# A change to a kernel

A Trainium2 kernel in raw Bass. Each change is traced through the code before it is run; then its result is given, and at the end why.

## The inputs

From the reference program:

~~~python
D_MODEL = 1024
BATCH = 1
SEQ = 512
DEPTH = 1
CHUNK = 64
N_MIXERS = 2
N_GDN_LAYERS = (DEPTH + N_MIXERS - 1) // N_MIXERS
N_SB_LAYERS = DEPTH // N_MIXERS
GDN_HEAD_DIM = 128
GDN_QK_HEADS = D_MODEL // GDN_HEAD_DIM
GDN_V_HEADS = 2 * GDN_QK_HEADS
GDN_KEY_DIM = GDN_QK_HEADS * GDN_HEAD_DIM
GDN_VAL_DIM = GDN_V_HEADS * GDN_HEAD_DIM
GDN_CONV_DIM = 2 * GDN_KEY_DIM + GDN_VAL_DIM
GDN_IN_DIM = GDN_CONV_DIM + GDN_VAL_DIM + 2 * GDN_V_HEADS
CONV_WIDTH = 4
SB_HEAD_DIM = 64
SB_HEADS = D_MODEL // SB_HEAD_DIM
Q_BLOCK = 128
FFN_HIDDEN = -(-(8 * D_MODEL) // (3 * 256)) * 256
EPS = 1e-6
kernel_name = "hybrid_gdn_stickbreaking_trunk"
_drawn_inputs = setup_inputs
def setup_inputs(seed: int = 0) -> dict:
    key = jax.random.key(seed)
    ks = jax.random.split(key, 20)
    nrm = jax.random.normal
    f32 = jnp.float32
    x = nrm(ks[0], (BATCH, SEQ, D_MODEL), f32)
    gdn_w_in = nrm(ks[1], (N_GDN_LAYERS, D_MODEL, GDN_IN_DIM), f32) * D_MODEL ** -0.5
    gdn_conv_w = nrm(ks[2], (N_GDN_LAYERS, GDN_CONV_DIM, CONV_WIDTH), f32) * CONV_WIDTH ** -0.5
    gdn_a_log = jnp.log(jax.random.uniform(ks[3], (N_GDN_LAYERS, GDN_V_HEADS), f32, 1.0, 16.0))
    dt = jnp.exp(jax.random.uniform(ks[4], (N_GDN_LAYERS, GDN_V_HEADS), f32,
                                    math.log(1e-3), math.log(1e-1)))
    gdn_dt_bias = dt + jnp.log(-jnp.expm1(-dt))
    gdn_norm_w = 1.0 + 0.02 * nrm(ks[5], (N_GDN_LAYERS, GDN_HEAD_DIM), f32)
    gdn_w_out = nrm(ks[6], (N_GDN_LAYERS, GDN_VAL_DIM, D_MODEL), f32) * GDN_VAL_DIM ** -0.5
    sb_w_qkv = nrm(ks[7], (N_SB_LAYERS, D_MODEL, 3 * D_MODEL), f32) * D_MODEL ** -0.5
    sb_w_o = nrm(ks[8], (N_SB_LAYERS, D_MODEL, D_MODEL), f32) * D_MODEL ** -0.5
    mix_norm_w = 1.0 + 0.02 * nrm(ks[9], (DEPTH, D_MODEL), f32)
    ffn_norm_w = 1.0 + 0.02 * nrm(ks[10], (DEPTH, D_MODEL), f32)
    ffn_w_gate = nrm(ks[11], (DEPTH, D_MODEL, FFN_HIDDEN), f32) * D_MODEL ** -0.5
    ffn_w_up = nrm(ks[12], (DEPTH, D_MODEL, FFN_HIDDEN), f32) * D_MODEL ** -0.5
    ffn_w_down = nrm(ks[13], (DEPTH, FFN_HIDDEN, D_MODEL), f32) * FFN_HIDDEN ** -0.5
    final_norm_w = 1.0 + 0.02 * nrm(ks[14], (D_MODEL,), f32)
    return {"x": x, "gdn_w_in": gdn_w_in, "gdn_conv_w": gdn_conv_w, "gdn_a_log": gdn_a_log,
            "gdn_dt_bias": gdn_dt_bias, "gdn_norm_w": gdn_norm_w, "gdn_w_out": gdn_w_out,
            "sb_w_qkv": sb_w_qkv, "sb_w_o": sb_w_o, "mix_norm_w": mix_norm_w,
            "ffn_norm_w": ffn_norm_w, "ffn_w_gate": ffn_w_gate, "ffn_w_up": ffn_w_up,
            "ffn_w_down": ffn_w_down, "final_norm_w": final_norm_w}
def setup_inputs(seed=0):
    import zlib
    import numpy as np
    out = dict(_drawn_inputs(seed))
    spreads = {}
    factors = {'gdn_norm_w': 4.45, 'mix_norm_w': 2.993, 'ffn_norm_w': 4.415, 'final_norm_w': 2.871}
    for name, (base, spread) in spreads.items():
        noise = np.random.default_rng([zlib.crc32(name.encode()), seed]).standard_normal(out[name].shape)
        drawn = base * np.exp(spread * noise) if base else spread * noise
        out[name] = __import__('jax').numpy.asarray(drawn.astype(out[name].dtype))
    for name, factor in factors.items():
        out[name] = (out[name] * factor).astype(out[name].dtype)
    return out
~~~

## The kernel

This version passes the check below. Parts that the changes do not touch are left out, as marked.

~~~python
from contextlib import ExitStack
import numpy as np
import concourse.bass as bass
from concourse import mybir
F32 = mybir.dt.float32
F32R = mybir.dt.float32r
ALU = mybir.AluOpType
ACT = mybir.ActivationFunctionType
P = 128
D = 1024
T = 512
NT = T // P
KD = D // P
HEADS = 16
GROUPS = HEADS // 2
CONV = 4
PADC = CONV - 1
FFN = 2816
KF = FFN // P
EPS = 1e-6
CONV_DIM = 4096
VAL = 2048
KO = VAL // P
LEVELS = (1, 2, 3, 4, 5, 6, 7)
IDENT, INCL, STRICT, PAIR = range(4)
LEVEL0 = 4
NCONST = LEVEL0 + len(LEVELS)
K_G, K_GC, K_NEG_EGC, K_DEC, K_EGL, K_BETA = range(6)
HALF = 4
RING = 4
SLOT_K = 6
UNITS_GROUP = 12
U_OUT = GROUPS * UNITS_GROUP
U_FFN = U_OUT + 4 * KD
U_DOWN = U_FFN + 4 * KF
DOWN_K = (6, 6, 5, 5)
Z_SLICES, QKV_SLICES = 16, 32
FILL = {"y0": 3, "y1": 0}
for _l in LEVELS:
    FILL[f"p{_l}"] = 1
    FILL[f"x{_l}"] = 1
FILL["p1"] = 2
FILL.update({"t": 4, "r": 5, "f": 4})
for _t in range(NT):
    FILL[f"z{_t}"] = 1
    FILL[f"s{_t}"] = 1
FILL.update({"kn": 4, "kk": 0, "end": 48})
FILL_LAST = {"y0": 8, "y1": 2}
for _l in LEVELS:
    FILL_LAST[f"p{_l}"] = 2 if _l > 3 else 0
    FILL_LAST[f"x{_l}"] = 2 if _l > 3 else _l // 3
FILL_LAST["p1"] = 6
FILL_LAST.update({"t": 0, "r": 1, "f": 1, "z0": 1, "s0": 1, "z1": 1, "s1": 1, "z2": 1, "s2": 0, "z3": 0, "s3": 0,
                  "kn": 3, "end": 21})
EXTRA_ROUND = {1: ((), ()), 2: ((0,), (0, 1)), 3: ((1,), (2, 3)), 4: ((2,), (4, 5)), 5: ((), (6, 7, 8, 9)),
               6: ((3,), (10, 11)), 7: ((4,), (12, 13))}
V_SILU_LEVEL = 5
NLE_SET = "natural_log_exp_and_others"
def shape_constants():
    i = np.arange(P)
    row, col = i[:, None], i[None, :]
    eye = (row == col).astype(np.float32)
    tabs = [eye, (row <= col).astype(np.float32), (row < col).astype(np.float32),
            eye - ((col == row + 1) & (row % 2 == 0)).astype(np.float32)]
    for lv in LEVELS:
        b = 1 << (lv - 1)
        off = (row // (2 * b) == col // (2 * b)) & ((row // b) % 2 == 1) & ((col // b) % 2 == 0)
        tabs.append(eye - off.astype(np.float32))
    return np.ascontiguousarray(np.stack(tabs, 1).astype(np.float32).reshape(P, NCONST * P))
def build(nc, x, w_in, conv_w, a_log, dt_bias, norm_w, w_out, mix_w, ffn_w, w_gate, w_up, w_down,
          fin_w, consts, out):
    with ExitStack() as ctx:
        def sem(name):
            return ctx.enter_context(nc.semaphore(name))
        place = [nc.sbuf_base + (-nc.sbuf_base) % 32]
        def sb(name, shape, dt=F32, at=None):
            size = 4
            for n in shape[1:]:
                size *= n
            where = place[0] if at is None else at
            if at is None:
                place[0] += -(-size // 32) * 32
            return nc.alloc_sbuf_tensor_at(name, shape, dt, offset=where)
        cst = sb("cst", [P, NCONST, P])
# ... lines 85 to 89 left out
        B_ZERO, B_EPS, B_ONE, B_QEPS = range(4)
# ... lines 91 to 110 left out
        x_at = place[0]
# ... lines 112 to 114 left out
        d_at = place[0]
        yr = sb("yr", [P, 2, NT, 2, P], F32R)
        dmat = sb("dmat", [P, 2, NT, P], at=d_at)
        dcmat = sb("dcmat", [P, 2, NT, P])
        p_at = place[0]
        pmat = sb("pmat", [P, 2, NT, P], F32R)
        fmat = sb("fmat", [P, 2, NT, P], F32R, at=p_at)
        qhat = sb("qhat", [P, 2, NT, P])
        attn = sb("attn", [P, 2, NT, P])
        kdec = sb("kdec", [P, 2, NT, P])
        qk, ktok = attn[:, 1, :, :], kdec[:, 1, :, :]
        qsq = sb("qsq", [P, T])
        ksq = sb("ksq", [P, NT, P])
        ksum = sb("ksum", [P, NT])
        rbuf = sb("rbuf", [P, 2, P])
        zbuf = sb("zbuf", [P, 2, P])
        state = sb("state", [P, 2, P])
        gates = sb("gates", [P, 6, HEADS, NT])
        gg = sb("gg", [P, 6, 2, NT])
        cwg = sb("cwg", [P, 4, CONV])
        s1 = sb("s1", [P, NT])
        rc = sb("rc", [P, NT])
        nk = sb("nk", [P, NT])
        cc = sb("cc", [P, 2, NT])
        cd = sb("cd", [P, 2, NT])
        ost_at = place[0]
        ost = sb("ost", [P, HEADS, T])
        xt_at = place[0]
        xt = sb("xt", [P, KD, T])
        assert place[0] <= nc.sbuf_usable_end, place[0]
        xs = sb("xs", [P, NT, D], at=work)
        xn = sb("xn", [P, NT, D], at=work + 16384)
        ss = sb("ss", [P, NT], at=work + 32768)
# ... lines 148 to 151 left out
        ba_hi = sb("ba_hi", [P, KD, P], F32R)
        ba_lo = sb("ba_lo", [P, KD, P], F32R)
        bat = sb("bat", [P, T])
        vrow = sb("vrow", [3 * KD + 1, P])
        alog = sb("alog", [P, HEADS])
        dtb = sb("dtb", [P, HEADS])
        ealog = sb("ealog", [P, HEADS])
        bt = sb("bt", [P, NT, HEADS])
        yt = sb("yt", [P, NT, HEADS])
        ab = sb("ab", [P, NT, HEADS])
        sp_ = sb("sp_", [P, NT, HEADS])
        gl_gc = sb("gl_gc", [P, HEADS * NT])
        o_hi = sb("o_hi", [P, KO, T], F32R, at=base)
        o_lo = sb("o_lo", [P, KO, T], F32R, at=ost_at)
        place[0] = base
        act_lo = sb("act_lo", [P, KF, T], F32R)
        h2_at = place[0]
        h2_hi = sb("h2_hi", [P, KD, T], F32R)
        h2_lo = sb("h2_lo", [P, KD, T], F32R)
        sq = sb("sq", [P, 4, T], at=place[0])
        act_hi = sb("act_hi", [P, KF, T], F32R)
        tmp = sb("tmp", [P, 2, T])
        rstd2 = sb("rstd2", [P, T])
        rstd3 = sb("rstd3", [P, NT])
        assert place[0] <= xt_at and base + 32768 <= h2_at
        yw = sb("yw", [P, 2, T], at=h2_at)
        ytok = sb("ytok", [P, NT, D], at=h2_at + 16384)
        bank = [ctx.enter_context(nc.psum_tensor(f"bank{i}", [P, T], F32)) for i in range(8)]
        b4 = [b[:, :].rearrange("p (t i) -> p t i", i=P) for b in bank]
        ident = cst[:, IDENT, :]
        def over_tiles(table):
            return cst[:, table, :].unsqueeze(1).to_broadcast([P, NT, P])
        def per_token(col, n=NT):
            return col.unsqueeze(2).to_broadcast([P, n, P])
# ... lines 186 to 210 left out
        vec_done = sem("vec_done")
        xt_in_bank = sem("xt_in_bank")
        xt_copied = sem("xt_copied")
        h_in_bank = sem("h_in_bank")
        h_hi_ready = sem("h_hi_ready")
        h_lo_ready = sem("h_lo_ready")
        ba_in_bank = sem("ba_in_bank")
        bat_copied = sem("bat_copied")
        ba_turned = sem("ba_turned")
        gate_act = sem("gate_act")
        gate_dve = sem("gate_dve")
        sums_in_bank = sem("sums_in_bank")
        bc_done = sem("bc_done")
        kk_done = sem("kk_done")
        kt_done = sem("kt_done")
        vt_done = sem("vt_done")
        p_done = sem("p_done")
        yr_done = sem("yr_done")
        xt_done = sem("xt_done")
        res_done = sem("res_done")
        yf_done = sem("yf_done")
        ks_done = sem("ks_done")
        z_done = sem("z_done")
        o_done = sem("o_done")
        sn_done = sem("sn_done")
# ... lines 236 to 303 left out
        yt_copied = sem("yt_copied")
        y_done = [sem(f"y_done{t}") for t in range(NT)]
        win = w_in.rearrange("(k p) n -> p k n", p=P)
        wov = w_out.rearrange("(k p) n -> p k n", p=P)
        wgv = w_gate.rearrange("(k p) n -> p k n", p=P)
        wuv = w_up.rearrange("(k p) n -> p k n", p=P)
        wdv = w_down.rearrange("(k p) n -> p k n", p=P)
        cwv = conv_w.rearrange("(n p) j -> p n j", p=P)
        nl = len(LEVELS)
        OUT_BANK = (6, 7, 0, 1, 6, 7, 6, 7)
        def out_source(p):
            if p < 12:
                tile, q = p // 3, p % 3
            elif p < 16:
                tile, q = p - 12, 3
            else:
                tile, q = p // 4, p % 4
            return tile, wout_raw[tile % 4][:, HALF * q:HALF * q + HALF, :], 16 * (tile // 4 + 1)
        def slices_before(fill, step):
            n = 0
            for name in fill:
                n += fill[name]
                if name == step:
                    break
            return n
        block = ctx.enter_context(nc.Block())
        @block.sync
        def _(sp):
            for t in range(NT):
                sp.dma_start(xs[:, t, :], x[t * P:(t + 1) * P, :]).then_inc(x_in[t], 16)
            sp.dma_start(ident, consts[:, IDENT * P:(IDENT + 1) * P]).then_inc(ident_in, 16)
            sp.dma_start(ba_raw[:, :, :], win[:, :, CONV_DIM + VAL + 32 - P:CONV_DIM + VAL + 32]).then_inc(ba_in, 16)
            def load_group(g, reuse):
                c = g * P
                if reuse:
                    sp.wait_ge(lo_ready, g * UNITS_GROUP - 8)
                sp.dma_start(wraw[0][:, :, 0:P], win[:, :, bass.ds(c, P)]).then_inc(w1_in[0], 16)
                sp.dma_start(wraw[0][:, :, P:2 * P], win[:, :, bass.ds(c + D, P)]).then_inc(w1_in[0], 16)
                if reuse:
                    sp.wait_ge(lo_ready, g * UNITS_GROUP - 4)
                sp.dma_start(wraw[1][:, :, :], win[:, :, bass.ds(c * 2 + 2 * D, 2 * P)]).then_inc(w1_in[1], 16)
                if reuse:
                    sp.wait_ge(lo_ready, g * UNITS_GROUP)
                sp.dma_start(wraw[2][:, :, :], win[:, :, bass.ds(c * 2 + CONV_DIM, 2 * P)]).then_inc(w1_in[2], 16)
            load_group(0, False)
            with sp.Fori(1, GROUPS) as g:
# ... lines 350 to 354 left out
            for c in range(4, KD):
                sp.wait_ge(lo_ready, U_OUT + 12 + (c - 3))
                sp.dma_start(wout_raw[c - 4][:, :, :], wov[:, :, c * P:(c + 1) * P]).then_inc(wo_in[c - 4], 16)
            def load_pair(j, half, gate_free, up_free):
                sp.wait_ge(lo_ready, gate_free)
                sp.dma_start(wraw[2 * half][:, :, :], wgv[:, :, bass.ds(j * 2 * P, 2 * P)]).then_inc(wf_in[2 * half], 16)
                sp.wait_ge(lo_ready, up_free)
                sp.dma_start(wraw[2 * half + 1][:, :, :], wuv[:, :, bass.ds(j * 2 * P, 2 * P)]).then_inc(wf_in[2 * half + 1], 16)
            load_pair(0, 0, U_OUT + 20, U_OUT + 24)
            load_pair(1, 1, U_OUT + 28, U_OUT + 32)
# ... lines 365 to 372 left out
            with sp.Fori(1, KD // 2) as i:
                for s in range(2):
                    sp.wait_ge(lo_ready, i * 8 + (U_DOWN - 8 + 4 * (s + 1)))
                    sp.dma_start(wdown_raw[s][:, :, :], wdv[:, :, bass.ds(i * 2 * P + s * P, P)]).then_inc(wd_in[s], 16)
            for t in range(NT):
                sp.wait_ge(y_done[t], 2)
# ... lines 379 to 381 left out
        def _(pool):
# ... lines 383 to 386 left out
            nc.gpsimd.tensor_tensor(ba_lo[:, :, :], ba_raw[:, :, :], ba_hi[:, :, :].bitcast(F32),
                                    ALU.subtract).then_inc(ba_ready, 1)
            def lo(n, slot, src):
                pool.wait_ge(hi_ready, n + 1)
                nc.gpsimd.tensor_tensor(wlo[slot][:, 0:src.shape[1], :], src, whi[slot][:, 0:src.shape[1], :].bitcast(F32),
                                        ALU.subtract).then_inc(lo_ready, 1)
            def group(g, first):
                for u in range(6):
# ... lines 395 to 403 left out
                            pool.wait_ge(units_used, n - (RING - 1))
                        if not first:
                            pool.sem_inc(slot_free, 1)
                        nc.gpsimd.tensor_copy(whi[m % RING][:, 0:HALF, :], src).then_inc(hi_ready, 1)
                        lo(n, m % RING, src)
            group(0, True)
            with pool.Fori(1, GROUPS) as g:
                group(g, False)
            def o_lo_of(k):
                pool.wait_ge(o_hi_ready, k + 1)
                nc.gpsimd.tensor_tensor(o_lo[:, k, :], ost[:, k, :], o_hi[:, k, :].bitcast(F32),
                                        ALU.subtract).then_inc(o_lo_ready, 1)
            heads_at = {0: range(0, 4), 1: range(4, 8), 2: range(8, 12), 5: range(12, 14), 11: range(14, 16)}
            for p in range(4 * KD):
                lo(U_OUT + p, p % RING, out_source(p)[1])
                for k in heads_at.get(p, ()):
                    o_lo_of(k)
            def pair(n0, half):
                for m in range(8):
                    up, f, hf = (m // 2) % 2, m // 4, m % 2
                    lo(n0 + m, m % RING, wraw[2 * half + up][:, HALF * hf:HALF * hf + HALF, f * P:(f + 1) * P])
            with pool.Fori(0, 5) as i:
                pair(i * 16 + U_FFN, 0)
                pair(i * 16 + (U_FFN + 8), 1)
            pair(U_FFN + 80, 0)
# ... lines 429 to 434 left out
        def _(pe):
            pe.wait_ge(ident_in, 16)
            pe.wait_ge(vec_in, 64)
            nv = 3 * KD + 1
            nc.tensor.transpose(bank[7][:, 0:nv], vrow[:, :], cst[0:nv, IDENT, 0:nv]).then_inc(vec_in_bank, 1)
            pe.wait_ge(xn_ready, NT)
            for k in range(KD):
# ... lines 442 to 454 left out
            def yr_bank(a, t):
                return bank[2 + 2 * a + t // 2][:, :].rearrange("p (t k i) -> p t k i", k=2, i=P)[:, t % 2, :, :]
            def unit(dst, slot, kk, rhs_hi, rhs_lo, k0, first, last):
                for k in range(kk):
                    for n, (w, r) in enumerate(((wlo, rhs_hi), (whi, rhs_lo), (whi, rhs_hi))):
                        mm = nc.tensor.matmul(dst, w[slot][:, k, :], r[:, k0 + k, :],
                                              start=(first and k == 0 and n == 0),
                                              stop=(last and k == kk - 1 and n == 2))
                mm.then_inc(units_used, 1)
            def project(g, n, start=False):
                u, k, m = n // KD, n % KD, n // HALF
                if k == 0:
                    if u < 2 and not start:
                        pe.wait_ge(zsilu_done, g * 2 - (1 - u))
                    elif u == 1:
                        pe.wait_ge(bat_copied, 1)
                    elif u >= 2:
                        pe.wait_ge(evac_done, g * 4 + (u - 1))
                if k % HALF == 0:
                    pe.wait_ge(lo_ready, g * UNITS_GROUP + (m + 1))
                for j, (w, r) in enumerate(((wlo, h_hi), (whi, h_lo), (whi, h_hi))):
                    mm = nc.tensor.matmul(bank[6 + u % 2][:, :], w[m % RING][:, k % HALF, :], r[:, k, :],
                                          start=(k == 0 and j == 0), stop=(k == KD - 1 and j == 2))
                if k % HALF == HALF - 1:
                    mm.then_inc(units_used, 1)
            def out_slice(m):
                p = m // HALF
                tile, q = p // 3, p % 3
                k = HALF * q + m % HALF
                if m % HALF == 0:
                    pe.wait_ge(lo_ready, U_OUT + p + 1)
                if tile == 0:
                    pe.wait_ge(o_lo_ready, k + 1)
                for j, (w, r) in enumerate(((wlo, o_hi), (whi, o_lo), (whi, o_hi))):
                    mm = nc.tensor.matmul(bank[OUT_BANK[tile]][:, :], w[p % RING][:, m % HALF, :], r[:, k, :],
                                          start=(k == 0 and j == 0), stop=False)
                if m % HALF == HALF - 1:
                    mm.then_inc(units_used, 1)
            for n in range(KD):
                project(0, n, True)
            pe.wait_ge(bat_copied, 1)
            for t in range(NT):
                mm = nc.tensor.transpose(b4[4][:, t, :], bat[:, t * P:(t + 1) * P], ident)
            mm.then_inc(ba_turned, 1)
            for k in range(KD):
                pe.wait_ge(x_in[k % NT], 16)
                if k >= 4:
                    pe.wait_ge(xt_copied, k - 3)
                for t in range(NT):
                    mm = nc.tensor.transpose(b4[k % 4][:, t, :], xs[:, t, k * P:(k + 1) * P], ident)
                mm.then_inc(xt_in_bank, 1)
                if k >= 2:
                    project(0, KD + k - 2, True)
            for n in range(KD + 6, 2 * KD):
                project(0, n, True)
            pe.wait_ge(ones_set, 1)
            pe.wait_ge(const_in, 16)
            pe.wait_ge(gate_dve, 6)
            gall = gates[:, K_G, :, :].rearrange("p h t -> p (h t)")
            nc.tensor.matmul(bank[5][:, 0:HEADS * NT], cst[:, INCL, :], gall, start=True, stop=True)
            nc.tensor.matmul(bank[5][:, HEADS * NT:2 * HEADS * NT], ones[:, :], gall,
                             start=True, stop=True).then_inc(sums_in_bank, 1)
            def gc_rows(g):
                pe.wait_ge(gg_done, g + 1)
                for a in range(2):
                    for t in range(NT):
                        mm = nc.tensor.matmul(b4[a][:, t, :], gg[:, K_G, a, t:t + 1].to_broadcast([P, P]),
                                              cst[:, INCL, :], start=True, stop=True)
                    mm.then_inc(bc_done, 1)
            def turn_keys(g):
                pe.wait_ge(silu_done, g * 2 + 1)
                for t in range(NT):
                    mm = nc.tensor.transpose(b4[3][:, t, :], kq[:, t, 0, :], ident)
                mm.then_inc(kt_done, 1)
            def key_products(g):
                pe.wait_ge(silu_done, g * 2 + 2)
                pe.wait_ge(egrow_done, g * 2 + 2)
                for t in range(NT):
                    mm = nc.tensor.matmul(bank[t // 2][:, (t % 2) * 256:(t % 2) * 256 + 256],
                                          kq[:, t, 0, :], kq[:, t, :, :].rearrange("p a i -> p (a i)"),
                                          start=True, stop=True)
                mm.then_inc(kk_done, 1)
            for n in range(2 * KD, 3 * KD):
                project(0, n)
            gc_rows(0)
            for n in range(3 * KD, QKV_SLICES):
                project(0, n)
            turn_keys(0)
            key_products(0)
            def delta_rule(g, last):
                plan = FILL_LAST if last else FILL
                issued = [0]
                def fill(step):
                    for _ in range(plan[step]):
                        n = issued[0]
                        if n < Z_SLICES:
                            project(g, QKV_SLICES + n)
                        elif last and n < Z_SLICES + 48:
                            out_slice(n - Z_SLICES)
                        elif n < Z_SLICES + QKV_SLICES:
                            project(g + 1, n - Z_SLICES)
                        issued[0] += 1
# ... lines 557 to 668 left out
            def square_sum(c):
                pe.wait_ge(x1sq_done, c + 1)
                nc.tensor.matmul(bank[5][:, :], ones[:, :], sq[:, c % 4, :],
                                 start=(c == 0), stop=(c == KD - 1)).then_inc(x1ss_done, 1)
# ... lines 673 to 687 left out
            def ffn_tile(n0, up, f, par, free, first_pass=False):
                if free:
                    pe.wait_ge(prod_done if up else gs_done, f - 1)
                for hf in range(2):
                    pe.wait_ge(lo_ready, n0 + (hf + 1))
                    if first_pass and hf == 1:
                        pe.wait_ge(h2_lo_ready, KD)
                    elif first_pass:
                        pe.wait_ge(h2_lo_ready, KD // 2)
                    unit(bank[2 * up + par][:, :], 2 * up + hf, HALF, h2_hi, h2_lo, HALF * hf, hf == 0, hf == 1)
            def ffn_pair(n0, f0, free):
                for f in range(2):
                    for up in range(2):
                        ffn_tile(n0 + (4 * f + 2 * up), up, f0 + f, f, free)
# ... lines 702 to 715 left out
            def down_tile(n0, c, s, free, first=False):
                if free:
                    pe.wait_ge(x2_done, c - 1)
                k0 = 0
                for q in range(4):
                    pe.wait_ge(lo_ready, n0 + (q + 1))
                    if first:
                        pe.wait_ge(act_lo_ready, k0 + DOWN_K[q])
                    unit(bank[6 + s][:, :], q, DOWN_K[q], act_hi, act_lo, k0, q == 0, q == 3)
                    k0 += DOWN_K[q]
            def finish_tile(c, s):
                pe.wait_ge(x2sq_done, c + 1)
                for t in range(NT):
                    mm = nc.tensor.matmul(bank[5][:, t:t + 1], tmp[:, s, t * P:(t + 1) * P], ones[:, 0:1],
                                          start=False, stop=False, skip_group_check=True)
                mm.then_inc(x2ss_done, 1)
                pe.wait_ge(yw_done, c + 1)
                for t in range(NT):
                    dst = bank[t][:, (c % 4) * P:(c % 4 + 1) * P]
                    mm = nc.tensor.transpose(dst, yw[:, s, t * P:(t + 1) * P], ident)
                mm.then_inc(yt_in_bank, 1)
# ... lines 737 to 746 left out
        def _(act):
            for n, vec in enumerate((mix_w, ffn_w, fin_w)):
                act.dma_start(vrow[n * KD:(n + 1) * KD, :], vec.rearrange("(k p) -> k p", p=P)).then_inc(vec_in, 16)
            act.dma_start(vrow[3 * KD:3 * KD + 1, :], norm_w.unsqueeze(0)).then_inc(vec_in, 16)
            act.dma_start(alog[:, :], a_log.unsqueeze(0).to_broadcast([P, HEADS])).then_inc(small_in, 16)
            act.dma_start(dtb[:, :], dt_bias.unsqueeze(0).to_broadcast([P, HEADS])).then_inc(small_in, 16)
            for u, first in enumerate((0, KD)):
                act.dma_start(cw[:, :, u, :], cwv[:, first:first + KD, :]).then_inc(small_in, 16)
            for u in range(2):
                act.dma_start(cw[:, :, 2 + u, :],
                              cwv[:, 2 * KD:4 * KD, :].rearrange("p (g u) j -> p g u j", u=2)[:, :, u, :]
                              ).then_inc(small_in, 16)
            act.dma_start(cst[:, 1:, :].rearrange("p a b -> p (a b)"), consts[:, P:]).then_inc(const_in, 16)
            act.preload_act_table_set(NLE_SET)
            for t in range(NT):
# ... lines 762 to 768 left out
            act.wait_ge(vec_in_bank, 1)
            nc.scalar.copy(vcol[:, :], bank[7][:, 0:3 * KD + 1]).then_inc(vec_done, 1)
            act.wait_ge(ba_in, 16)
            nc.scalar.copy(ba_hi[:, :, :], ba_raw[:, :, :]).then_inc(ba_hi_ready, 1)
            act.wait_ge(vec_done, 1)
            for k in range(KD):
# ... lines 775 to 778 left out
            act.wait_ge(ba_in_bank, 1)
            nc.scalar.copy(bat[:, :], bank[7][:, :]).then_inc(bat_copied, 1)
            act.wait_ge(ba_turned, 1)
            nc.scalar.activation(bt[:, :, :], b4[4][:, :, P - 32:P - 16], ACT.Exp, scale=-1.0).then_inc(gate_act, 1)
            act.wait_ge(gate_dve, 2)
            nc.scalar.activation(ab[:, :, :], ab[:, :, :], ACT.Exp, scale=-1.0).then_inc(gate_act, 1)
            act.wait_ge(gate_act, 3)
            nc.scalar.activation(ab[:, :, :], ab[:, :, :], ACT.Ln, bias=biases[:, B_ONE:B_ONE + 1]).then_inc(gate_act, 1)
            for k in range(KD):
                act.wait_ge(xt_in_bank, k + 1)
                nc.scalar.copy(xt[:, k, :], bank[k % 4][:, :]).then_inc(xt_copied, 1)
            def evac(g, u):
                act.wait_ge(units_used, g * UNITS_GROUP + 2 * (u + 1))
                nc.scalar.copy(raw[:, u, PADC:PADC + T], bank[6 + u % 2][:, :]).then_inc(evac_done, 1)
            act.wait_ge(sums_in_bank, 1)
            flat = [gates[:, k, :, :].rearrange("p h t -> p (h t)") for k in range(6)]
            nc.scalar.activation(flat[K_NEG_EGC], bank[5][:, 0:HEADS * NT], ACT.Exp).then_inc(gate_act, 1)
            nc.scalar.activation(flat[K_EGL], bank[5][:, HEADS * NT:2 * HEADS * NT], ACT.Exp).then_inc(gate_act, 1)
            act.wait_ge(gate_dve, 9)
            nc.scalar.activation(flat[K_DEC], gl_gc[:, :], ACT.Exp).then_inc(gate_act, 1)
            act.wait_ge(pad_set, 1)
            evac(0, 0)
            evac(0, 1)
            def silu_kq(g):
                for n in range(2):
                    act.wait_ge(conv_done, g * 2 + n + 1)
                    nc.scalar.activation(kq[:, :, n, :], dcmat[:, n, :, :], ACT.Silu).then_inc(silu_done, 1)
            def take_keys(g):
                act.wait_ge(kt_done, g + 1)
                nc.scalar.copy(ktok[:, :, :], b4[3][:, :, :]).then_inc(ktok_copied, 1)
                for t in range(NT):
                    nc.scalar.activation(ksq[:, t, :], b4[3][:, t, :], ACT.Square, accum_out=ksum[:, t:t + 1]).then_inc(ksq_done, 1)
            def square_q(g):
                act.wait_ge(silu_done, g * 2 + 2)
                nc.scalar.activation(qsq[:, :].rearrange("p (t i) -> p t i", i=P), kq[:, :, 1, :],
                                     ACT.Square).then_inc(sq_done, 1)
            def decay(g):
                for a in range(2):
                    act.wait_ge(arg_done, g * 2 + a + 1)
                    nc.scalar.activation(qhat[:, a, :, :], b4[a][:, :, :], ACT.Exp).then_inc(egrow_done, 1)
                for a in range(2):
                    nc.scalar.activation(dmat[:, a, :, :], dmat[:, a, :, :], ACT.Exp).then_inc(dexp_done, 1)
            def key_length(g):
                act.wait_ge(s1_done, g + 1)
                nc.scalar.activation(nk[:, :], s1[:, :], ACT.Ln).then_inc(nkln_done, 1)
                act.wait_ge(nkln_done, g + 1)
                nc.scalar.activation(nk[:, :], nk[:, :], ACT.Exp, scale=0.5).then_inc(nk_done, 1)
            def take_kq(g):
                act.wait_ge(kk_done, g + 1)
                for hf in range(2):
                    pairs = bank[hf][:, :].rearrange("p (t a i) -> p t a i", a=2, i=P)
                    act.wait_ge(a_chain, g * 4 + 4)
                    nc.scalar.copy(qk[:, 2 * hf:2 * hf + 2, :], pairs[:, :, 1, :]).then_inc(qk_copied, 1)
            evac(0, 2)
            silu_kq(0)
# ... lines 834 to 840 left out
            def round_unit(n, slot, src, loaded=None, loads=None):
                if loaded is not None:
                    act.wait_ge(loaded, loads)
                act.wait_ge(units_used, n - (RING - 1))
                nc.scalar.copy(whi[slot][:, 0:src.shape[1], :], src).then_inc(hi_ready, 1)
            def round_out(p):
                tile, src, loads = out_source(p)
                round_unit(U_OUT + p, p % RING, src, wo_in[tile % 4], loads)
            def round_o(k):
                act.wait_ge(fin_done, k + 1)
                nc.scalar.copy(o_hi[:, k, :], ost[:, k, :]).then_inc(o_hi_ready, 1)
            def delta_rule(g, last):
                plan = FILL_LAST if last else FILL
                taken = [0]
                def evac_before(step):
                    done = min(slices_before(plan, step), Z_SLICES if last else 48) // KD
                    while taken[0] < done:
                        u = taken[0]
                        if u < 2:
                            if last:
                                act.wait_ge(fin_done, g * 2)
                            act.wait_ge(units_used, g * UNITS_GROUP + 2 * (u + 5))
                            nc.scalar.activation(sz[:, u, :], bank[6 + u][:, :], ACT.Silu).then_inc(zsilu_done, 1)
                        else:
                            evac(g + 1, u - 2)
                        taken[0] += 1
                for a in range(2):
                    act.wait_ge(a_done, g * 2 + a + 1)
                    nc.scalar.copy(yr[:, a, :, 1, :], amat[:, a, :, :]).then_inc(ar_done, 1)
                for i, lv in enumerate(LEVELS):
                    evac_before(f"p{lv}")
# ... lines 872 to 882 left out
                    lo_half, hi_half = (1 if i == 0 else 0), (1 if i == nl - 1 else 2)
                    for a in range(2):
                        act.wait_ge(yr_done, g * (2 * nl) + 2 * i + a + 1)
                        for hf in range(2):
                            pair = bank[2 + 2 * a + hf][:, :].rearrange("p (t k i) -> p t k i", k=2, i=P)
                            op = nc.scalar.copy(yr[:, a, 2 * hf:2 * hf + 2, lo_half:hi_half, :],
                                                pair[:, :, lo_half:hi_half, :])
                        op.then_inc(yr_copied, 1)
                evac_before("t")
                for a in range(2):
                    act.wait_ge(xt_done, g * 2 + a + 1)
                    nc.scalar.copy(xmat[:, a, :, :], b4[a][:, :, :]).then_inc(x_copied, 1)
                if last:
                    round_out(5)
                evac_before("f")
                for t in range(NT):
                    evac_before(f"z{t}")
                    act.wait_ge(z_done, g * NT + t + 1)
                    nc.scalar.copy(zbuf[:, :, :].rearrange("p a i -> p (a i)"), bank[1][:, 0:2 * P]).then_inc(z_copied, 1)
                    if last and t < 3:
                        round_out(6 + t)
                if not last:
                    silu_kq(g + 1)
                act.preload_act_table_set(NLE_SET)
                if not last:
                    take_keys(g + 1)
# ... lines 909 to 937 left out
            for p in range(11, 16):
                round_out(p)
            def round_ffn(n0, half, m, first=False, loads=None):
                up, f, hf = (m // 2) % 2, m // 4, m % 2
                need = loads if m in (0, 2) else None
                round_unit(n0 + m, m % RING, wraw[2 * half + up][:, HALF * hf:HALF * hf + HALF, f * P:(f + 1) * P],
                           wf_in[2 * half + up] if need is not None else None, need)
            def take_x1(c):
                act.wait_ge(x1_done, c + 1)
                if c >= 4:
                    act.wait_ge(x1ss_done, c - 3)
                nc.scalar.activation(sq[:, c % 4, :], xt[:, c, :], ACT.Square).then_inc(x1sq_done, 1)
                nc.scalar.activation(h2_hi[:, c, :], xt[:, c, :], ACT.Copy, scale=ffnw[:, c:c + 1]).then_inc(h2_hi_ready, 1)
# ... lines 951 to 963 left out
            nc.scalar.activation(rstd2[:, :], rstd2[:, :], ACT.Exp, scale=-0.5).then_inc(rstd2_done, 1)
            def ffn_pair(f0, n0, half, loads, next_loads):
                for f in range(2):
                    for q in range(4):
# ... lines 968 to 976 left out
                    act.wait_ge(prod2_done, f0 + (f + 1))
                    nc.scalar.copy(act_hi[:, bass.ds(f0 + f, 1), :].squeeze(1), tmp[:, f, :]).then_inc(act_hi_ready, 1)
            def round_down(c, s, q):
                k = sum(DOWN_K[:q])
                round_unit(U_DOWN + 4 * c + q, q, wdown_raw[s][:, k:k + DOWN_K[q], :],
                           wd_in[s] if q == 0 else None, 16 * (c // 2 + 1))
# ... lines 983 to 986 left out
            def take_x2(c):
                act.wait_ge(x2_done, c + 1)
                if c >= 2:
                    act.wait_ge(x2ss_done, c - 1)
                    act.wait_ge(yt_in_bank, c - 1)
                else:
                    act.wait_ge(act_lo_ready, KF)
                nc.scalar.activation(tmp[:, c % 2, :], xt[:, c, :], ACT.Square).then_inc(x2sq_done, 1)
                nc.scalar.activation(yw[:, c % 2, :], xt[:, c, :], ACT.Copy, scale=finw[:, c:c + 1]).then_inc(yw_done, 1)
            for c in range(KD):
# ... lines 997 to 999 left out
                if c == 4:
                    act.wait_ge(yt_in_bank, 4)
                    for t in range(NT):
                        nc.scalar.copy(ytok[:, t, 0:T], bank[t][:, :]).then_inc(yt_copied, 1)
                take_x2(c)
            act.preload_act_table_set(NLE_SET)
# ... lines 1006 to 1014 left out
        def _(dve):
# ... lines 1016 to 1019 left out
            for k in range(KD):
                dve.wait_ge(h_hi_ready, k + 1)
                nc.vector.scalar_tensor_tensor(out=h_lo[:, k, :], in0=bank[k % 4][:, :], scalar=mixw[:, k:k + 1],
                                               in1=h_hi[:, k, :].bitcast(F32), op0=ALU.mult,
                                               op1=ALU.subtract).then_inc(h_lo_ready, 1)
            dve.wait_ge(small_in, 96)
            dve.wait_ge(gate_act, 2)
            nc.vector.tensor_tensor(yt[:, :, :], b4[4][:, :, P - 16:P], dtb[:, :].unsqueeze(1).to_broadcast([P, NT, HEADS]),
                                    ALU.add).then_inc(gate_dve, 1)
            dve.wait_ge(gate_dve, 1)
            nc.vector.scalar_tensor_tensor(out=ab[:, :, :], in0=yt[:, :, :], scalar=-1.0, in1=yt[:, :, :],
                                           op0=ALU.mult, op1=ALU.max).then_inc(gate_dve, 1)
            nc.vector.tensor_scalar(bt[:, :, :], bt[:, :, :], 1.0, None, ALU.add).then_inc(gate_dve, 1)
            dve.wait_ge(gate_dve, 3)
            by_head = [gates[:, k, :, :].rearrange("p h t -> p t h") for k in range(6)]
# ... lines 1035 to 1037 left out
            nc.vector.scalar_tensor_tensor(out=sp_[:, :, :], in0=yt[:, :, :], scalar=0.0, in1=ab[:, :, :],
                                           op0=ALU.max, op1=ALU.add).then_inc(gate_dve, 1)
            dve.wait_ge(gate_dve, 5)
            nc.vector.scalar_tensor_tensor(out=by_head[K_G], in0=sp_[:, :, :], scalar=-1.0,
                                           in1=ealog[:, :].unsqueeze(1).to_broadcast([P, NT, HEADS]),
                                           op0=ALU.mult, op1=ALU.mult).then_inc(gate_dve, 1)
            dve.wait_ge(gate_act, 6)
            nc.vector.tensor_copy(flat[K_GC], bank[5][:, 0:HEADS * NT]).then_inc(gate_dve, 1)
            nc.vector.tensor_scalar(flat[K_NEG_EGC], flat[K_NEG_EGC], -1.0, None, ALU.mult).then_inc(gate_dve, 1)
            dve.wait_ge(gate_dve, 7)
            nc.vector.tensor_tensor(gl_gc[:, :], bank[5][:, HEADS * NT:2 * HEADS * NT], flat[K_GC],
                                    ALU.subtract).then_inc(gate_dve, 1)
            dve.wait_ge(gate_act, 7)
            dve.wait_ge(xt_copied, KD)
            nc.vector.memset(raw[:, :, 0:PADC], 0.0).then_inc(pad_set, 1)
            dve.wait_ge(gate_dve, 9)
            def take_taps(g):
                nc.vector.tensor_copy(cwg[:, :, :], cw[:, bass.ds(g, 1), :, :].squeeze(1)).then_inc(cwg_done, 1)
                dve.wait_ge(cwg_done, g + 1)
            def take_scalars(g):
                nc.vector.tensor_copy(gg[:, :, :, :], gates[:, :, bass.ds(g * 2, 2), :]).then_inc(gg_done, 1)
                dve.wait_ge(gg_done, g + 1)
            def convolve(g, j, n, tiles, accs, step, done):
                u, acc = tiles[n], accs[n]
                src = raw[:, u, j:j + T].rearrange("p (t i) -> p t i", i=P)
                if j == CONV - 1:
                    dve.wait_ge(evac_done, g * 4 + (u + 1))
                    nc.vector.tensor_scalar(acc, src, cwg[:, u, j:j + 1], None, ALU.mult).then_inc(step, 1)
                else:
                    dve.wait_ge(step, g * 6 + 2 * (CONV - 2 - j) + n + 1)
                    nc.vector.scalar_tensor_tensor(out=acc, in0=src, scalar=cwg[:, u, j:j + 1], in1=acc,
                                                   op0=ALU.mult, op1=ALU.add).then_inc(done if j == 0 else step, 1)
            kq_acc = (dcmat[:, 0, :, :], dcmat[:, 1, :, :])
            v_acc = tuple(va[:, a, :].rearrange("p (t i) -> p t i", i=P) for a in range(2))
            def convolve_kq(g, j, n):
                convolve(g, j, n, (1, 0), kq_acc, conv_step, conv_done)
            def convolve_v(g, j):
                for n in range(2):
                    convolve(g, j, n, (2, 3), v_acc, vconv_step, vconv_done)
            def exponents(g):
                for a in range(2):
                    dve.wait_ge(bc_done, g * 2 + a + 1)
                    for t in range(NT):
                        op = nc.vector.tensor_scalar(dmat[:, a, t, :], b4[a][:, t, :], gg[:, K_GC, a, t:t + 1], 0.0,
                                                     ALU.subtract, ALU.min)
                    op.then_inc(arg_done, 1)
            def column_factors(g):
                dve.wait_ge(ksq_done, g * 4 + 4)
                nc.vector.tensor_scalar(s1[:, :], ksum[:, :], EPS, None, ALU.add).then_inc(s1_done, 1)
                dve.wait_ge(s1_done, g + 1)
                nc.vector.reciprocal(rc[:, :], s1[:, :]).then_inc(c_chain, 1)
                dve.wait_ge(c_chain, g * 3 + 1)
                nc.vector.tensor_tensor(cc[:, :, :], gg[:, K_BETA, :, :], rc[:, :].unsqueeze(1).to_broadcast([P, 2, NT]),
                                        ALU.mult).then_inc(c_chain, 1)
                dve.wait_ge(c_chain, g * 3 + 2)
                nc.vector.tensor_tensor(cd[:, :, :], cc[:, :, :], gg[:, K_DEC, :, :], ALU.mult).then_inc(c_chain, 1)
            def decay_times_c(g):
                dve.wait_ge(silu_done, g * 2 + 2)
                for a in range(2):
                    dve.wait_ge(dexp_done, g * 2 + a + 1)
                    for t in range(NT):
                        nc.vector.scalar_tensor_tensor(out=dcmat[:, a, t, :], in0=dmat[:, a, t, :], scalar=cc[:, a, t:t + 1],
                                                       in1=cst[:, STRICT, :], op0=ALU.mult, op1=ALU.mult).then_inc(dc_done, 1)
            def unit_plus_n(g):
                dve.wait_ge(kk_done, g + 1)
                for a in range(2):
                    dve.wait_ge(dc_done, g * 8 + 4 * a + 4)
                    for hf in range(2):
                        pairs = bank[hf][:, :].rearrange("p (t a i) -> p t a i", a=2, i=P)
                        nc.vector.tensor_tensor(amat[:, a, 2 * hf:2 * hf + 2, :], pairs[:, :, 0, :],
                                                dcmat[:, a, 2 * hf:2 * hf + 2, :], ALU.mult).then_inc(a_chain, 1)
                for a in range(2):
                    dve.wait_ge(a_chain, g * 4 + 2 * a + 2)
                    nc.vector.tensor_tensor(amat[:, a, :, :], amat[:, a, :, :], over_tiles(IDENT), ALU.add).then_inc(a_done, 1)
            take_taps(0)
            take_scalars(0)
# ... lines 1114 to 1119 left out
            unit_plus_n(0)
            def delta_rule(g, last):
                convolve_v(g, 3)
                def between_levels(i):
# ... lines 1124 to 1141 left out
                for i, lv in enumerate(LEVELS):
                    for a in range(2):
                        dve.wait_ge(p_done, g * (2 * nl) + 2 * i + a + 1)
                        if i > 0:
                            dve.wait_ge(yr_done, g * (2 * nl) + 2 * (i - 1) + a + 1)
                        nc.vector.tensor_tensor(pmat[:, a, :, :], b4[a][:, :, :], over_tiles(LEVEL0 + i), ALU.mult).then_inc(pm_done, 1)
                    between_levels(i)
                dve.wait_ge(a_chain, g * 4 + 4)
                for a in range(2):
                    for t in range(NT):
                        nc.vector.scalar_tensor_tensor(out=dcmat[:, a, t, :], in0=ident, scalar=cc[:, a, t:t + 1],
                                                       in1=dcmat[:, a, t, :], op0=ALU.mult,
                                                       op1=ALU.add).then_inc(dg_done, 1)
                dve.wait_ge(qk_copied, g * 2 + 2)
                for a in range(2):
# ... lines 1157 to 1252 left out
INPUTS = ("x", "gdn_w_in", "gdn_conv_w", "gdn_a_log", "gdn_dt_bias", "gdn_norm_w", "gdn_w_out",
          "mix_norm_w", "ffn_norm_w", "ffn_w_gate", "ffn_w_up", "ffn_w_down")
def kernel(**inputs):
    import concourse.bacc as bacc
    from concourse.bass_utils import run_bass_kernel_spmd
    nc = bacc.Bacc("TRN2", target_bir_lowering=False, num_devices=1)
    arrays = {name: np.ascontiguousarray(np.asarray(inputs[name])[0]) for name in INPUTS}
    arrays["final_norm_w"] = np.ascontiguousarray(inputs["final_norm_w"])
    arrays["shape_constants"] = shape_constants()
    args = [nc.dram_tensor(f"in_{name}", a.shape, F32, kind="ExternalInput").ap() for name, a in arrays.items()]
    result = nc.dram_tensor("result", (T, D), F32, kind="ExternalOutput").ap()
    build(nc, *args, result)
    r = run_bass_kernel_spmd(nc, [{f"in_{name}": a for name, a in arrays.items()}], core_ids=[0])
    return r.results[0]["result"].reshape(1, T, D)
~~~

## The check

Each version is built for the chip and then run in the instruction-level simulator with its race detector on. The run must end, and the outputs must be finite and agree with the reference within bounds. A version can fail by a data race, a semaphore race, a deadlock, NaN or inf, wrong values, a read of memory that it has not written, or a refusal by the build. The simulator fills memory that was never written with NaN and refuses most reads of bytes that still belong to an earlier tile.

## Change 1, to the kernel above

~~~diff
--- before.py
+++ after.py
@@ -45,15 +45,11 @@
     FILL[f"z{_t}"] = 1
     FILL[f"s{_t}"] = 1
 FILL.update({"kn": 4, "kk": 0, "end": 48})
-FILL_LAST = {"y0": 8, "y1": 2}
-for _l in LEVELS:
-    FILL_LAST[f"p{_l}"] = 2 if _l > 3 else 0
-    FILL_LAST[f"x{_l}"] = 2 if _l > 3 else _l // 3
-FILL_LAST["p1"] = 6
-FILL_LAST.update({"t": 0, "r": 1, "f": 1, "z0": 1, "s0": 1, "z1": 1, "s1": 1, "z2": 1, "s2": 0, "z3": 0, "s3": 0,
-                  "kn": 3, "end": 21})
-EXTRA_ROUND = {1: ((), ()), 2: ((0,), (0, 1)), 3: ((1,), (2, 3)), 4: ((2,), (4, 5)), 5: ((), (6, 7, 8, 9)),
-               6: ((3,), (10, 11)), 7: ((4,), (12, 13))}
+FILL_LAST = {"y0": 6, "y1": 1, "p1": 3, "x1": 2, "p2": 2, "x2": 2, "p3": 0, "x3": 0, "p4": 0, "x4": 2, "p5": 2,
+             "x5": 2, "p6": 2, "x6": 2, "p7": 2, "x7": 1, "t": 2, "r": 3, "f": 1, "z0": 1, "s0": 1, "z1": 1,
+             "s1": 1, "z2": 1, "s2": 0, "z3": 0, "s3": 0, "kn": 3, "end": 21}
+EXTRA_ROUND = {1: ((), ()), 2: ((), ()), 3: ((0, 1), (0, 1)), 4: ((2,), (2, 3, 4)), 5: ((3,), (5, 6, 7)),
+               6: ((4,), (8, 9, 10)), 7: ((5,), (11, 12, 13))}
 V_SILU_LEVEL = 5
 NLE_SET = "natural_log_exp_and_others"
 def shape_constants():
@@ -124,7 +120,7 @@
         kdec = sb("kdec", [P, 2, NT, P])
         qk, ktok = attn[:, 1, :, :], kdec[:, 1, :, :]
         qsq = sb("qsq", [P, T])
-        ksq = sb("ksq", [P, NT, P])
+        ksq = sb("ksq", [P, NT, P], at=x_at)
         ksum = sb("ksum", [P, NT])
         rbuf = sb("rbuf", [P, 2, P])
         zbuf = sb("zbuf", [P, 2, P])
@@ -132,6 +128,9 @@
         gates = sb("gates", [P, 6, HEADS, NT])
         gg = sb("gg", [P, 6, 2, NT])
         cwg = sb("cwg", [P, 4, CONV])
+        gc_parts = sb("gc_parts", [P, P], F32R)
+        pick = sb("pick", [P, HEADS * NT], F32R)
+        pickg = sb("pickg", [P, 2, NT], F32R)
         s1 = sb("s1", [P, NT])
         rc = sb("rc", [P, NT])
         nk = sb("nk", [P, NT])
@@ -161,6 +160,8 @@
         ab = sb("ab", [P, NT, HEADS])
         sp_ = sb("sp_", [P, NT, HEADS])
         gl_gc = sb("gl_gc", [P, HEADS * NT])
+        gc_twice = sb("gc_twice", [P, 2, HEADS * NT])
+        gc_first = sb("gc_first", [P, P], F32R)
         o_hi = sb("o_hi", [P, KO, T], F32R, at=base)
         o_lo = sb("o_lo", [P, KO, T], F32R, at=ost_at)
         place[0] = base
@@ -220,6 +221,11 @@
         gate_act = sem("gate_act")
         gate_dve = sem("gate_dve")
         sums_in_bank = sem("sums_in_bank")
+        gc_twice_made = sem("gc_twice_made")
+        gc_turned = sem("gc_turned")
+        gc_first_made = sem("gc_first_made")
+        gc_parts_made = sem("gc_parts_made")
+        pick_made = sem("pick_made")
         bc_done = sem("bc_done")
         kk_done = sem("kk_done")
         kt_done = sem("kt_done")
@@ -313,7 +319,7 @@
         OUT_BANK = (6, 7, 0, 1, 6, 7, 6, 7)
         def out_source(p):
             if p < 12:
-                tile, q = p // 3, p % 3
+                tile, q = 2 * (p // 6) + p % 2, p % 6 // 2
             elif p < 16:
                 tile, q = p - 12, 3
             else:
@@ -413,7 +419,7 @@
                 pool.wait_ge(o_hi_ready, k + 1)
                 nc.gpsimd.tensor_tensor(o_lo[:, k, :], ost[:, k, :], o_hi[:, k, :].bitcast(F32),
                                         ALU.subtract).then_inc(o_lo_ready, 1)
-            heads_at = {0: range(0, 4), 1: range(4, 8), 2: range(8, 12), 5: range(12, 14), 11: range(14, 16)}
+            heads_at = {1: range(0, 3), 2: range(3, 6), 3: range(6, 9), 4: range(9, 11), 5: range(11, 14), 11: range(14, 16)}
             for p in range(4 * KD):
                 lo(U_OUT + p, p % RING, out_source(p)[1])
                 for k in heads_at.get(p, ()):
@@ -479,7 +485,7 @@
                     mm.then_inc(units_used, 1)
             def out_slice(m):
                 p = m // HALF
-                tile, q = p // 3, p % 3
+                tile, q = 2 * (p // 6) + p % 2, p % 6 // 2
                 k = HALF * q + m % HALF
                 if m % HALF == 0:
                     pe.wait_ge(lo_ready, U_OUT + p + 1)
@@ -505,8 +511,6 @@
                 mm.then_inc(xt_in_bank, 1)
                 if k >= 2:
                     project(0, KD + k - 2, True)
-            for n in range(KD + 6, 2 * KD):
-                project(0, n, True)
             pe.wait_ge(ones_set, 1)
             pe.wait_ge(const_in, 16)
             pe.wait_ge(gate_dve, 6)
@@ -518,8 +522,8 @@
                 pe.wait_ge(gg_done, g + 1)
                 for a in range(2):
                     for t in range(NT):
-                        mm = nc.tensor.matmul(b4[a][:, t, :], gg[:, K_G, a, t:t + 1].to_broadcast([P, P]),
-                                              cst[:, INCL, :], start=True, stop=True)
+                        mm = nc.tensor.matmul(b4[a][:, t, :], pickg[:, a, t:t + 1].to_broadcast([P, P]),
+                                              gc_parts[:, :], start=True, stop=True)
                     mm.then_inc(bc_done, 1)
             def turn_keys(g):
                 pe.wait_ge(silu_done, g * 2 + 1)
@@ -534,6 +538,11 @@
                                           kq[:, t, 0, :], kq[:, t, :, :].rearrange("p a i -> p (a i)"),
                                           start=True, stop=True)
                 mm.then_inc(kk_done, 1)
+            for n in range(KD + 6, 2 * KD):
+                project(0, n, True)
+            pe.wait_ge(gc_twice_made, 2)
+            nc.tensor.transpose(bank[5][:, P:2 * P], gc_twice[:, :, :].rearrange("p k n -> p (k n)"),
+                                ident).then_inc(gc_turned, 1)
             for n in range(2 * KD, 3 * KD):
                 project(0, n)
             gc_rows(0)
@@ -796,6 +805,10 @@
             nc.scalar.activation(flat[K_EGL], bank[5][:, HEADS * NT:2 * HEADS * NT], ACT.Exp).then_inc(gate_act, 1)
             act.wait_ge(gate_dve, 9)
             nc.scalar.activation(flat[K_DEC], gl_gc[:, :], ACT.Exp).then_inc(gate_act, 1)
+            act.wait_ge(gc_turned, 1)
+            half = HEADS * NT
+            nc.scalar.copy(gc_parts[0:half, :], bank[5][0:half, P:2 * P]).then_inc(gc_first_made, 1)
+            nc.scalar.copy(gc_first[half:P, :], bank[5][half:P, P:2 * P]).then_inc(gc_first_made, 1)
             act.wait_ge(pad_set, 1)
             evac(0, 0)
             evac(0, 1)
@@ -892,8 +905,6 @@
                 for a in range(2):
                     act.wait_ge(xt_done, g * 2 + a + 1)
                     nc.scalar.copy(xmat[:, a, :, :], b4[a][:, :, :]).then_inc(x_copied, 1)
-                if last:
-                    round_out(5)
                 evac_before("f")
                 for t in range(NT):
                     evac_before(f"z{t}")
@@ -1047,6 +1058,15 @@
             dve.wait_ge(gate_dve, 7)
             nc.vector.tensor_tensor(gl_gc[:, :], bank[5][:, HEADS * NT:2 * HEADS * NT], flat[K_GC],
                                     ALU.subtract).then_inc(gate_dve, 1)
+            for k in range(2):
+                nc.vector.tensor_copy(gc_twice[:, k, :], bank[5][:, 0:HEADS * NT]).then_inc(gc_twice_made, 1)
+            dve.wait_ge(gc_first_made, 2)
+            half = HEADS * NT
+            nc.vector.tensor_tensor(gc_parts[half:P, :], bank[5][half:P, P:2 * P], gc_first[half:P, :].bitcast(F32),
+                                    ALU.subtract).then_inc(gc_parts_made, 1)
+            nc.vector.tensor_tensor(pick[:, :], ident[:, 0:half], ident[:, half:P], ALU.add).then_inc(pick_made, 1)
+            dve.wait_ge(gc_parts_made, 1)
+            dve.wait_ge(pick_made, 1)
             dve.wait_ge(gate_act, 7)
             dve.wait_ge(xt_copied, KD)
             nc.vector.memset(raw[:, :, 0:PADC], 0.0).then_inc(pad_set, 1)
@@ -1055,6 +1075,8 @@
                 nc.vector.tensor_copy(cwg[:, :, :], cw[:, bass.ds(g, 1), :, :].squeeze(1)).then_inc(cwg_done, 1)
                 dve.wait_ge(cwg_done, g + 1)
             def take_scalars(g):
+                nc.vector.tensor_copy(pickg[:, :, :].rearrange("p a t -> p (a t)"),
+                                      pick[:, bass.ds(g * 2 * NT, 2 * NT)])
                 nc.vector.tensor_copy(gg[:, :, :, :], gates[:, :, bass.ds(g * 2, 2), :]).then_inc(gg_done, 1)
                 dve.wait_ge(gg_done, g + 1)
             def convolve(g, j, n, tiles, accs, step, done):
~~~

### Trace

1. The diff in order:
- `FILL_LAST` and `EXTRA_ROUND` get new counts and lists.
- `ksq` moves to `x_at`.
- New persistent tiles: `gc_parts`, `pick`, `pickg`. New startup tiles: `gc_twice`, `gc_first`. There are five new semaphores.
- `out_source` and `out_slice` interleave tiles 0/1 and 2/3. `heads_at` changes.
- PE: the bank 5 sums come before `project(0, 14..15)`, a transpose into bank 5 columns 128..255 is added, and `gc_rows` uses `pickg` and `gc_parts`.
- ACT: two copies out of bank 5; `round_out(5)` after "t" is removed.
- DVE: two `gc_twice` copies, a subtract, `pick`, waits, and a `pickg` copy in `take_scalars`.

2. Totals of `FILL_LAST`. Cumulative: y0 6, y1 7, p1 10, x1 12, p2 14, x2 16, x4 18, p5 20, x5 22, p6 24, x6 26, p7 28, x7 29, t 31, r 34, f 35, z0 36, s0 37, z1 38, s1 39, z2 40, kn 43, end 64. 16 + 48 = 64, so every z slice and every out slice up to p = 11 is issued.

3. Does ACT drain z in time? `evac_before("p1")` gives 10//8 = 1, so bank 6 is taken at `units_used` 94. `evac_before("p3")` gives 16//8 = 2, so bank 7 is taken at 96. PE reaches 96 in fill x2, ahead of level 3. There is no cycle.

4. `o_hi` sits at `base`, probably over the h operands that the z slices read (that declaration is left out). `round_o(0)` is now at level 3, after `evac_before("p3")` has waited for `units_used` 96, and that is the last z unit. The loop body that applies `EXTRA_ROUND` is left out, but it follows that call. All reads of h are finished by then.

5. Can out slices overwrite bank 6 or 7 before Silu reads them? p = 1 is now tile 1, bank 7, first at n = 20. It waits `lo_ready` 98, which needs `hi_ready` 98 from `round_out(1)`. ACT issues that after both Silus, and the Trainium skill's PSUM page gives ScalarE a strict FIFO queue. The reads precede the writes.

6. Ring waits, `units_used >= 96 + p - 3`:
- p = 0..3 need 93..96, met by x2.
- p = 4 (level 6) needs 97, which is n = 19, in p5.
- p = 5 (level 7) needs 98, which is n = 23, in p6.
- p = 6 after z0 needs 99 (n = 27, p7). p = 7 after z1 needs 100 (n = 31, r). p = 8 after z2 needs 101 (n = 35, z0).
Each is supplied by PE work ahead of the level that asks.

7. Pool order: lo0, lo1, o0-2, lo2, o3-5, lo3, o6-8, lo4, o9-10, lo5, o11-13. PE demands:
- n = 16, 17 (x4) need `o_lo_ready` 1, 2 from ACT level 3.
- n = 18, 19 (p5) need 3, 4: `o_hi` 2 and 3 and `round_out(2)`, level 4.
- n = 24, 25 (x6) need 5, 6: head 5 is level 5.
- n = 26, 27 (p7) need 7, 8: head 7 and `round_out(3)`, level 5.
- n = 32..34 need 9..11: level 6.
- n = 35 (z0) needs 12: `round_out(5)` and head 11, level 7.
`fin_done` up to 14 is already awaited as `g * 2` with g = 7. No cycle appears on the printed lines.

8. Do interleaved sources outrun their loads? `round_out` waits `wo_in[tile % 4]`. Reload of `wout_raw[0]` waits `lo_ready` 109, which is the lo of p = 12, still tile 0's last use. Initial loads are in left-out lines. The freeing values 88, 92, 96 of the group loads suggest that tiles 0 and 1 need no out unit. PE and `out_source` use the same formula, and (tile, q) covers each of 12 pairs once.

9. Bank 1 is now reached at p = 7, n = 44, in "end", where it used to be n = 52. The last printed reader is ACT's `zbuf` copy of t = 3. `lo_ready` 104 only follows the copy of t = 1. PE's own wait on `z_copied` is in left-out lines, though the t = 3 output products need `zbuf` before "end". Any DVE reader of that bank after that copy, in the last group, is not printed. This remains a residual doubt.

10. Startup ordering. PE waits `gate_dve` 6 before projects 14 and 15. The gate chain needs `ba_turned` and ACT operations only, so those projects are not needed. DVE writes `gc_twice` after `gate_act` 6. ACT's next needed value, `gate_dve` 9, is the `gl_gc` operation before it. ACT waits `gc_turned` after incrementing `gate_act` to 7. PE transposes before `project(0, 16)`, which needs `evac_done`. This order is acyclic.

11. Bank 5 collisions. The transpose waits `gc_twice_made` 2; DVE had by then seen `gate_act` 6, so ACT's exponentials have ended, and DVE's reads precede in its FIFO. ACT reads alone until `gc_first_made` 2, then DVE reads. Later PE writes come after `gg_done`, which DVE issues afterwards. Accesses are serialised.

12. Values and legality. Column h*4+t of the sums lands on rows h*4+t and 64+h*4+t. `gc_parts` rows 0..63 (ACT) hold the rounded value and rows 64..127 (DVE) hold the rest. Every row is written. `pick` has ones at n and 64+n; `pickg` starts at 8g, equal to (2g+a)*4+t. The product is high plus low, the same running sum to near fp32. The subtract has one PSUM input, all operands start at partition 64, and both matmul operands are F32R.

13. `pickg` is copied without an increment. Is it complete at `gg_done`? The gg copy follows on DVE's FIFO, and its increment comes on completion. The previous readers finished before `bc_done`, which `exponents` awaits. `pick` and both halves of `gc_parts` are awaited before the first copy.

14. `ksq` over `x_at`. It is only scratch; `accum_out` goes to `ksum`. ACT writes it after `kt_done`, which PE raises in `turn_keys`. PE completes in order, so if that transpose follows the scan, `xmat` reads are over. Lines 112-114, which name the occupant, are left out. Persistent space changes by -2048 + 512 + 256 + 32 = -1248 bytes. The assertion against `xt_at` loses that much slack; its total cannot be formed exactly.

15. Weighed: no certain fault is found. The riskiest accesses are the earlier bank 1 writes and the `ksq` overlay, both resting partly on unseen lines. For bank 7, `pe.wait_ge(lo_ready, U_OUT + p + 1)` closes the new order. The forecast is that the version passes.

Verdict before the run: it passes the check (chance of passing: 80 in 100).

### Result

The version passed the check.

## Why change 1 passed

A near version deadlocked:

~~~text
DeadlockException: Deadlock detected!
simulate(): machine quiescent with 17 timeline(s) still parked — deadlock:
  core 0 I-342: parked on SemWait { wait: SyncWait { sync_type: semaphore, id: 127, ant_name: Some("units_used"), wait_mode: sem_ge_imm, wait_value: Some(5), wait_reg: None }, receive_overhead_ns: 35 }
  core 0 I-3560: parked on SemWait { wait: SyncWait { sync_type: semaphore, id: 150, ant_name: Some("gc_turned"), wait_mode: sem_ge_imm, wait_value: Some(1), wait_reg: None }, receive_overhead_ns: 8 }
[cut]
~~~

From that version to this one:

~~~diff
--- before.py
+++ after.py
@@ -512,6 +512,4 @@
                 if k >= 2:
                     project(0, KD + k - 2, True)
-            for n in range(KD + 6, 2 * KD):
-                project(0, n, True)
             pe.wait_ge(ones_set, 1)
             pe.wait_ge(const_in, 16)
@@ -541,10 +539,10 @@
                                           start=True, stop=True)
                 mm.then_inc(kk_done, 1)
-            for n in range(2 * KD, 2 * KD + 4):
-                project(0, n)
+            for n in range(KD + 6, 2 * KD):
+                project(0, n, True)
             pe.wait_ge(gc_twice_made, 2)
             nc.tensor.transpose(bank[5][:, P:2 * P], gc_twice[:, :, :].rearrange("p k n -> p (k n)"),
                                 ident).then_inc(gc_turned, 1)
-            for n in range(2 * KD + 4, 3 * KD):
+            for n in range(2 * KD, 3 * KD):
                 project(0, n)
             gc_rows(0)
~~~

The place most easily broken is the start-up handshake around the new transpose. ACT holds `act.wait_ge(gc_turned, 1)` ahead of `evac(0, 0)`. On PE, `project(0, 16)` has u = 2 and k = 0, so it needs `pe.wait_ge(evac_done, g * 4 + (u - 1))`, which is `evac_done` at 1. The transpose that raises `gc_turned` must therefore be issued before project 16. Here it is: `for n in range(2 * KD, 3 * KD)` comes after it. Its own input, `gc_twice_made` at 2, rests on `gate_act` 6 and DVE work, not on any evacuation.

The near version issued `for n in range(2 * KD, 2 * KD + 4)` before the transpose. PE stopped at project 16 for an evacuation, while ACT stood before it at `gc_turned` >= 1, as the message shows for I-3560. Projects 0 to 15 give 4 units, so the wait for `units_used` >= 5 in I-342 is likely Pool's ring wait downstream. The message is cut, so PE's own parked wait is not shown.

The deciding rule comes from the code: both engines meet their waits in program order, so a producer may not stand behind a wait that its consumer feeds only after its own wait on that producer. The message confirms it.

In the last group, `lo_ready` at `U_OUT + p + 1` keeps the interleaved tiles out of banks 6 and 7 until both Silu reads are issued.

On a chip. No chip run of this version is shown, and a pass in the simulator leaves that open.

The trace in hindsight. The forecast was right. Step 10 decided it: "PE transposes before `project(0, 16)`, which needs `evac_done`" is exactly the order that the near version broke. The recount agrees on 64 slices in `FILL_LAST`, `units_used` 94 and 96 for the two z evacuations, 97 to 101 for p = 4 to 8, the first bank 1 slice at n = 44, and the change of -1248 bytes. Steps 4, 8, 9 and 14 rested partly on left-out lines: where `round_o` is called, the first output loads, the last readers of bank 1, and what lies at `x_at`. The pass settles those doubts for the simulator's checks; it does not print the lines that close them.

To carry over. When a two-engine handshake is inserted into a start-up sequence, check on the producing engine that no wait ahead of the new increment depends on work that the consuming engine does only after its new wait.
